# A change to a kernel

A Trainium2 kernel in Tile. Each change is traced through the code before it is run; then its result is given, and at the end why.

## The inputs

From the reference program:

~~~python
D_MODEL = 2048
BATCH = 1
SEQ = 256
DEPTH = 2
N_A = DEPTH // 2
N_B = DEPTH - N_A
POOL_WINDOWS = (2, 4, 8, 16)
N_POOL_GROUPS = len(POOL_WINDOWS)
POOL_GROUP_DIM = D_MODEL // N_POOL_GROUPS
QK_NOPE_DIM = 128
QK_ROPE_DIM = 64
V_HEAD_DIM = 128
N_HEADS = D_MODEL // V_HEAD_DIM
KV_LORA_RANK = D_MODEL // 4
Q_LORA_RANK = ((1536 * D_MODEL // 7168 + 127) // 128) * 128
Q_HEAD_DIM = QK_NOPE_DIM + QK_ROPE_DIM
SM_SCALE = Q_HEAD_DIM ** -0.5
ROPE_THETA = 10000.0
Q_BLOCK = 128
FFN_DIM = ((8 * D_MODEL // 3 + 255) // 256) * 256
N_MOD = 6
EPS = 1e-6
kernel_name = "yoco_pool_mla_adaln_trunk"
_drawn_inputs = setup_inputs
def setup_inputs(seed: int = 0) -> dict:
    key = jax.random.key(seed)
    ks = jax.random.split(key, 32)
    f32 = jnp.float32
    def nrm(k, shape, std):
        return jax.random.normal(k, shape, f32) * std
    def gain(k, shape):
        return 1.0 + 0.02 * jax.random.normal(k, shape, f32)
    D, F, H = D_MODEL, FFN_DIM, N_HEADS
    positions = (jax.random.randint(ks[2], (BATCH, 1), 0, 1024, dtype=jnp.int32)
                 + jnp.arange(SEQ, dtype=jnp.int32)[None, :])
    return {
        "x": nrm(ks[0], (BATCH, SEQ, D), 1.0),
        "c": nrm(ks[1], (BATCH, D), 1.0),
        "positions": positions,
        "mod_w": nrm(ks[3], (DEPTH, D, N_MOD * D), 0.5 * D ** -0.5),
        "mod_b": nrm(ks[4], (DEPTH, N_MOD * D), 0.02),
        "norm_mix": gain(ks[5], (DEPTH, D)),
        "norm_ffn": gain(ks[6], (DEPTH, D)),
        "pool_w": nrm(ks[7], (N_A, N_POOL_GROUPS, POOL_GROUP_DIM, POOL_GROUP_DIM), POOL_GROUP_DIM ** -0.5),
        "pool_scale": gain(ks[8], (N_A, D)),
        "kv_mod_w": nrm(ks[9], (D, 2 * D), 0.5 * D ** -0.5),
        "kv_mod_b": nrm(ks[10], (2 * D,), 0.02),
        "kv_in_norm": gain(ks[11], (D,)),
        "w_dkv": nrm(ks[12], (D, KV_LORA_RANK), D ** -0.5),
        "kv_norm": gain(ks[13], (KV_LORA_RANK,)),
        "w_uk": nrm(ks[14], (KV_LORA_RANK, H * QK_NOPE_DIM), KV_LORA_RANK ** -0.5),
        "w_uv": nrm(ks[15], (KV_LORA_RANK, H * V_HEAD_DIM), KV_LORA_RANK ** -0.5),
        "w_kr": nrm(ks[16], (D, QK_ROPE_DIM), D ** -0.5),
        "w_dq": nrm(ks[17], (N_B, D, Q_LORA_RANK), D ** -0.5),
        "q_norm": gain(ks[18], (N_B, Q_LORA_RANK)),
        "w_uq": nrm(ks[19], (N_B, Q_LORA_RANK, H * Q_HEAD_DIM), Q_LORA_RANK ** -0.5),
        "w_o": nrm(ks[20], (N_B, H * V_HEAD_DIM, D), (H * V_HEAD_DIM) ** -0.5),
        "ffn_gate": nrm(ks[21], (DEPTH, D, F), D ** -0.5),
        "ffn_up": nrm(ks[22], (DEPTH, D, F), D ** -0.5),
        "ffn_down": nrm(ks[23], (DEPTH, F, D), F ** -0.5),
        "final_norm": gain(ks[24], (D,)),
    }
def setup_inputs(seed=0):
    import zlib
    import numpy as np
    out = dict(_drawn_inputs(seed))
    spreads = {}
    factors = {'norm_mix': 8.0,
     'norm_ffn': 6.677,
     'pool_scale': 8.0,
     'kv_mod_b': 8.0,
     'kv_in_norm': 26.648,
     'kv_norm': 33.003,
     'q_norm': 26.88,
     'final_norm': 8.107}
    for name, (base, spread) in spreads.items():
        noise = np.random.default_rng([zlib.crc32(name.encode()), seed]).standard_normal(out[name].shape)
        drawn = base * np.exp(spread * noise) if base else spread * noise
        out[name] = __import__('jax').numpy.asarray(drawn.astype(out[name].dtype))
    for name, factor in factors.items():
        out[name] = (out[name] * factor).astype(out[name].dtype)
    return out
~~~

## The kernel

This version passes the check below.

~~~python
from contextlib import ExitStack, nullcontext
import numpy as np
import concourse.bass as bass
import concourse.tile as tile
from concourse import mybir
from concourse._compat import with_exitstack
F32 = mybir.dt.float32
F32R = mybir.dt.float32r
I32 = mybir.dt.int32
AF = mybir.ActivationFunctionType
ALU = mybir.AluOpType
AX = mybir.AxisListType
P = 128
T = 256
NT = T // P
D = 2048
KD = D // P
CH = 512
ND = D // CH
F = 5632
NF = F // CH
H = 16
NOPE = 128
ROPE = 64
HALF = ROPE // 2
QH = NOPE + ROPE
LORA = 512
KL = LORA // P
SCALE = QH ** -0.5
EPS = 1e-6
WINDOWS = (2, 4, 8, 16)
NEG = -1e30
MAGIC = 12582912.0
C_ID = 0
C_MASK = C_ID + P
C_SWAP = C_MASK + P
C_FREQ = C_SWAP + P
C_SIGN = C_FREQ + 1
C_END = C_SIGN + 1
BAND_W = T + P
FFN_STEPS = "p0 p1 t0 p2 t1 p3 t2 p4 p5 d0 t3 t4 p6 t5 d1 p7 t6 p8 t7 p9 t8 d2 p10 t9 t10 d3".split()
BEGUN = 5
GM_PE = (3, 8, KD - 2, KD - 1)
R_FFN0, R_MLA, R_FFN1 = 0.8, 0.6, 1.0
R_G0, R_G1 = 0, 0
LATE, MLA_LATE = 2, 16
V_C, V_NM, V_NF, V_KVIN, V_KVN, V_QN, V_END = 0, 16, 48, 80, 96, 100, 104
def shape_constants():
    con = np.zeros((P, C_END), np.float32)
    con[:, C_ID:C_ID + P] = np.eye(P, dtype=np.float32)
    q = np.arange(P)
    con[:, C_MASK:C_MASK + P] = np.where(q[None, :] <= q[:, None], 0.0, NEG)
    con[q, C_SWAP + (q ^ HALF)] = 1.0
    freq = (10000.0 ** (-np.arange(0, ROPE, 2, dtype=np.float64) / ROPE)).astype(np.float32)
    con[:, C_FREQ] = freq[q % HALF]
    con[:, C_SIGN] = np.where(q % ROPE < HALF, -1.0, 1.0)
    band = np.zeros((P, len(WINDOWS), BAND_W), np.float32)
    t = np.arange(T)
    for g, w in enumerate(WINDOWS):
        lag = t[None, :] - t[:, None]
        cnt = np.minimum(t + 1, w).astype(np.float32)
        full = np.where((lag >= 0) & (lag < w), np.float32(1.0) / cnt[None, :], np.float32(0.0))
        full = (full - np.eye(T, dtype=np.float32)).astype(np.float32)
        band[:, g, :T] = full[:P]
        band[:, g, T:] = full[P:, P:]
    return con, band.reshape(P, -1)
@with_exitstack
def tile_trunk(ctx: ExitStack, tc: tile.TileContext, a: dict, out: bass.AP):
    nc = tc.nc
    sync, act, dve, pe, pool = nc.sync, nc.scalar, nc.vector, nc.tensor, nc.gpsimd
    const = ctx.enter_context(tc.tile_pool(name="const", bufs=1))
    work = ctx.enter_context(tc.tile_pool(name="work", bufs=1))
    psum = ctx.enter_context(tc.tile_pool(name="psum", bufs=8, space=bass.MemoryType.PSUM))
    n_names = [0]
    def nm(s):
        n_names[0] += 1
        return f"{s}_{n_names[0]}"
    def raw_t(shape, dt=F32):
        return work.tile(shape, dt, tag="raw", bufs=6, name=nm("raw"))
    def hl_t(shape, dt=F32R):
        return work.tile(shape, dt, tag="hl", bufs=6, name=nm("hl"))
    def act_t(shape, dt=F32R):
        return work.tile(shape, dt, tag="act", bufs=8, name=nm("act"))
    def t2k(shape, dt=F32):
        return work.tile(shape, dt, tag="t2k", bufs=7, name=nm("t2k"))
    def small(shape, dt=F32, bufs=4):
        return work.tile(shape, dt, tag="sm", bufs=bufs, name=nm("sm"))
    def ps_t():
        return psum.tile([P, CH], F32, tag="ps", name=nm("ps"))
    con = const.tile([P, C_END], F32, name="con")
    sync.dma_start(con, a["con"])
    ident = con[:, C_ID:C_ID + P]
    mask = con[:, C_MASK:C_MASK + P]
    swap = con[:, C_SWAP:C_SWAP + P]
    ones = const.tile([P, P], F32, name="ones")
    pool.memset(ones, 1.0)
    mhalf = const.tile([P, NT], F32, name="mhalf")
    pool.memset(mhalf, -0.5)
    vrows = t2k([V_END, P])
    sync.dma_start(vrows[V_C:V_C + 16], a["c"].rearrange("b (r q) -> (b r) q", q=P))
    sync.dma_start(vrows[V_NM:V_NM + 32], a["norm_mix"].rearrange("l (r q) -> (l r) q", q=P))
    sync.dma_start(vrows[V_NF:V_NF + 32], a["norm_ffn"].rearrange("l (r q) -> (l r) q", q=P))
    sync.dma_start(vrows[V_KVIN:V_KVIN + 16], a["kv_in_norm"].rearrange("(r q) -> r q", q=P))
    sync.dma_start(vrows[V_KVN:V_KVN + 4], a["kv_norm"].rearrange("(r q) -> r q", q=P))
    sync.dma_start(vrows[V_QN:V_QN + 4], a["q_norm"].rearrange("l (r q) -> (l r) q", q=P))
    vps = ps_t()
    pe.transpose(vps[:, :V_END], vrows, ident[:V_END, :V_END])
    vcol = const.tile([P, V_END], F32, name="vcol")
    dve.tensor_copy(vcol, vps[:, :V_END])
    s_col = const.tile([P, KD], F32, name="s_col")
    act.activation(s_col, vcol[:, V_C:V_C + KD], AF.Silu)
    x = const.tile([P, NT, D], F32, name="x")
    cols = const.tile([P, 10, KD], F32, name="cols")
    class Part:
        def __init__(self, w, b, done):
            self.w, self.b, self.done, self.kt = w, b, done, 0
        def unit(self):
            if self.kt == 0:
                self.acc = work.tile([P, D], F32, tag="acc", bufs=2, name=nm("acc"))
                pool.memset(self.acc, 0.0)
                sync.dma_start(self.acc[0:1, :], self.b)
            r = raw_t([P, D])
            sync.dma_start(r, self.w[self.kt * P:(self.kt + 1) * P, :])
            self.add(r)
            self.kt += 1
            if self.kt == KD:
                self.done(self.acc)
        def add(self, r):
            dve.scalar_tensor_tensor(out=self.acc, in0=r, scalar=s_col[:, self.kt:self.kt + 1],
                                     in1=self.acc, op0=ALU.mult, op1=ALU.add)
    class SharedPart(Part):
        def add(self, r):
            if self.kt == 0:
                self.banks = [ps_t() for _ in range(ND)]
            if self.kt not in GM_PE:
                super().add(r)
                return
            if self.kt == KD - 2:
                for j in range(ND):
                    pe.matmul(self.banks[j], lhsT=ones, rhs=self.acc[:, j * CH:(j + 1) * CH], start=False, stop=False)
            rep = t2k([P, P])
            act.activation(rep, ones, AF.Copy, scale=s_col[:, self.kt:self.kt + 1])
            for j in range(ND):
                pe.matmul(self.banks[j], lhsT=rep, rhs=r[:, j * CH:(j + 1) * CH], start=self.kt == GM_PE[0],
                          stop=self.kt == KD - 1)
    class BlockPart:
        def __init__(self, w, b, col, done, shared):
            self.w, self.b, self.col, self.done, self.shared, self.kt = w, b, col, done, shared, 0
            self.banks = None
        def unit(self):
            pick = slice(self.col, self.col + CH)
            if self.kt == 0:
                self.acc = work.tile([P, 2, CH], F32, tag="acc", bufs=2, name=nm("acc"))
                pool.memset(self.acc, 0.0)
                sync.dma_start(self.acc[0:1], self.b.rearrange("o (i n) -> o i n", i=2)[:, :, pick])
                if self.shared:
                    self.banks = [ps_t() for _ in range(2)]
            r = raw_t([P, 2, 2, CH])
            rows = self.w[self.kt * P:(self.kt + 2) * P, :].rearrange("(k p) (i n) -> p k i n", p=P, i=2)
            for k in range(2):
                sync.dma_start(r[:, k], rows[:, k, :, pick])
            for k in range(2):
                s_ = s_col[:, self.kt + k:self.kt + k + 1]
                if self.shared and k == 1:
                    for i in range(2):
                        pe.matmul(self.banks[i][0:1, :], lhsT=s_, rhs=r[:, k, i, :], start=self.kt == 0,
                                  stop=self.kt == KD - 2)
                else:
                    dve.scalar_tensor_tensor(out=self.acc, in0=r[:, k], scalar=s_, in1=self.acc,
                                             op0=ALU.mult, op1=ALU.add)
            self.kt += 2
            if self.kt == KD:
                self.done(self.acc, self.banks)
    def to_cols(fin):
        def done(acc):
            pt = ps_t()
            for j in range(KD):
                pe.matmul(pt[:, j:j + 1], lhsT=acc[:, j * P:(j + 1) * P], rhs=ones[:, 0:1], start=True, stop=True)
            fin(pt[:, :KD])
        return done
    def shift_to(i):
        return to_cols(lambda pt: dve.tensor_copy(cols[:, i, :], pt))
    def scale_to(i, g):
        return to_cols(lambda pt: dve.scalar_tensor_tensor(
            out=cols[:, i, :], in0=pt, scalar=1.0, in1=vcol[:, g:g + KD], op0=ALU.add, op1=ALU.mult))
    gates = {}
    def gate_to(name):
        def done(acc):
            g = work.tile([P, D], F32, tag="gate", bufs=1, name=nm("gate"))
            for j in range(ND):
                pt = ps_t()
                js = slice(j * CH, (j + 1) * CH)
                pe.matmul(pt, lhsT=ones, rhs=acc[:, js], start=True, stop=True)
                act.activation(g[:, js], pt, AF.Copy)
            gates[name] = g
        return done
    def mod_part(l, i, done):
        cs = slice(i * D, (i + 1) * D)
        return Part(a["mod_w"][l][:, cs], a["mod_b"][l:l + 1, cs], done)
    def kv_part(i, done):
        cs = slice(i * D, (i + 1) * D)
        return Part(a["kv_mod_w"][:, cs], a["kv_mod_b"][None, cs], done)
    C_SM0, C_AM0, C_SF0, C_AF0, C_SKV, C_AKV, C_SM1, C_AM1, C_SF1, C_AF1 = range(10)
    background = []
    def push(part, units=KD):
        background.extend([part] * units)
    def pump(n):
        for _ in range(min(n, len(background))):
            background.pop(0).unit()
    def pump_to(left):
        pump(len(background) - left)
    rate, credit = [0.0], [0.0]
    def tick():
        credit[0] += rate[0]
        while credit[0] >= 1.0:
            credit[0] -= 1.0
            pump(1)
    def split(r, shape):
        tick()
        hi, lo = hl_t(shape), hl_t(shape)
        with tc.high_priority(offset=100):
            act.activation(hi, r, AF.Copy)
        with tc.high_priority(offset=100):
            dve.tensor_tensor(out=lo, in0=r, in1=hi.bitcast(F32), op=ALU.subtract)
        return hi, lo
    early = {}
    def w_unit(src):
        if repr(src) in early:
            return early.pop(repr(src))
        shape = [P, KL, src.shape[1]]
        r = raw_t(shape)
        sync.dma_start(r, src.rearrange("(k p) n -> p k n", p=P))
        return split(r, shape)
    def w_early(src):
        early[repr(src)] = w_unit(src)
    def mm3(dst, sh, sl, wh, wl, first, last):
        pe.matmul(dst, lhsT=sh, rhs=wl, start=first, stop=False)
        pe.matmul(dst, lhsT=sh, rhs=wh, start=False, stop=False)
        pe.matmul(dst, lhsT=sl, rhs=wh, start=False, stop=last)
    def proj_unit(banks, t_, hi, lo, first, last):
        order = [(k, tok) for k in range(KL) for tok in range(NT)]
        if last:
            order.sort(key=lambda o: o[1])
        for k, tok in order:
            ts_ = slice(tok * P, (tok + 1) * P)
            mm3(banks[tok], t_[:, 0, k, ts_], t_[:, 1, k, ts_], hi[:, k, :], lo[:, k, :],
                first and k == 0, last and k == KL - 1)
    def proj(src, tiles):
        banks = [ps_t() for _ in range(NT)]
        for u in range(len(tiles)):
            hi, lo = w_unit(src[u * CH:(u + 1) * CH, :])
            proj_unit(banks, tiles[u], hi, lo, u == 0, u == len(tiles) - 1)
        return banks
    ssq = [None]
    def stat_start():
        ssq[0] = work.tile([P, NT, ND], F32, tag="ssq", bufs=2, name=nm("ssq"))
    def stat_piece(tok, j):
        junk = work.tile([P, CH], mybir.dt.bfloat16, tag="junk", bufs=1, name=nm("junk"))
        act.activation(junk, x[:, tok, j * CH:(j + 1) * CH], AF.Square, accum_out=ssq[0][:, tok, j:j + 1])
    def rsqrt_mean(dst, ss, n):
        v = small([P, NT])
        dve.tensor_scalar(out=v, in0=ss, scalar1=1.0 / n, scalar2=EPS, op0=ALU.mult, op1=ALU.add)
        pool.tensor_tensor(out=dst, in0=v, in1=mhalf, op=ALU.pow)
    def stat_finish():
        with tc.high_priority(offset=2000):
            ss = small([P, NT])
            dve.tensor_reduce(out=ss, in_=ssq[0], axis=AX.X, op=ALU.add)
            rstd = work.tile([P, NT], F32, tag="rstd", bufs=2, name=nm("rstd"))
            rsqrt_mean(rstd, ss, D)
        return rstd
    def scaled(rstd, j):
        pieces = []
        for tok in range(NT):
            xr = t2k([P, CH])
            dve.tensor_scalar(out=xr, in0=x[:, tok, j * CH:(j + 1) * CH], scalar1=rstd[:, tok:tok + 1], scalar2=None,
                              op0=ALU.mult)
            pieces.append(xr)
        return pieces
    def diagonals(rstd):
        dg = t2k([P, NT, P])
        for tok in range(NT):
          with urgent():
            dve.tensor_scalar(out=dg[:, tok, :], in0=ident, scalar1=rstd[:, tok:tok + 1], scalar2=None, op0=ALU.mult)
        return dg
    def modulated(dg, j, targets):
        with urgent() if j == 0 else nullcontext():
            return modulated_(dg, j, targets)
    def modulated_(dg, j, targets):
        tiles = [act_t([P, 2, KL, T]) for _ in targets]
        for h2 in range(2):
            pt = ps_t().rearrange("p (k t) -> p k t", k=2)
            for kk in range(2):
                for tok in range(NT):
                    d0 = j * CH + (2 * h2 + kk) * P
                    pe.matmul(pt[:, kk, tok * P:(tok + 1) * P], lhsT=x[:, tok, d0:d0 + P], rhs=dg[:, tok, :],
                              start=True, stop=True)
            for (ca, cb), t_ in zip(targets, tiles):
                for kk in range(2):
                    k = 2 * h2 + kk
                    scale, bias = (cols[:, i, j * KL + k:j * KL + k + 1] for i in (ca, cb))
                    full = t2k([P, T])
                    act.activation(full, pt[:, kk, :], AF.Identity, scale=scale, bias=bias)
                    act.activation(t_[:, 0, k, :], full, AF.Copy)
                    dve.tensor_tensor(out=t_[:, 1, k, :], in0=full, in1=t_[:, 0, k, :].bitcast(F32), op=ALU.subtract)
        return tiles
    def urgent():
        return tc.high_priority(offset=2000)
    def add_gated(bank, g, tok, j, stat):
        with urgent() if stat else nullcontext():
            add_gated_(bank, g, tok, j, stat)
    def add_gated_(bank, g, tok, j, stat):
        js = slice(j * CH, (j + 1) * CH)
        t_ = t2k([P, CH])
        dve.tensor_tensor(out=t_, in0=bank, in1=g[:, js], op=ALU.mult)
        dve.tensor_tensor(out=x[:, tok, js], in0=x[:, tok, js], in1=t_, op=ALU.add)
        if stat:
            stat_piece(tok, j)
    GATE, UP = range(2)
    def ffn_weights(l):
        return a["ffn_gate"][l], a["ffn_up"][l], a["ffn_down"][l]
    class Begun:
        def __init__(self, w, c, held):
            self.w, self.c, self.held, self.part = w[:, c * CH:(c + 1) * CH], c, held, None
        def block(self, j, t_):
            if not self.held or j == 0:
                self.banks = [ps_t() for _ in range(NT)]
            hi, lo = w_unit(self.w[j * CH:(j + 1) * CH, :])
            ends = not self.held
            proj_unit(self.banks, t_, hi, lo, ends or j == 0, ends or j == ND - 1)
            if not self.held:
                for tok in range(NT):
                    if j == 0:
                        act.activation(self.part[:, tok, :], self.banks[tok], AF.Copy)
                    else:
                        dve.tensor_tensor(out=self.part[:, tok, :], in0=self.banks[tok], in1=self.part[:, tok, :],
                                          op=ALU.add)
        def result(self):
            return [self.banks[tok] if self.held else self.part[:, tok, :] for tok in range(NT)]
    def begin(l, chunks, held):
        begun = {}
        for c in chunks:
            begun[c] = [Begun(w, c, c in held) for w in ffn_weights(l)[:2]]
            if c not in held:
                both = act_t([P, 2, NT, CH], F32)
                for i in range(2):
                    begun[c][i].part = both[:, i]
        return begun
    def ffn(l, hT, gate_name, begun, then, last_piece=None):
        wd = ffn_weights(l)[2]
        mids, nat, groups = {}, {}, [[0, 1, 2], [3, 4, 5], [6, 7, 8], [9, 10]]
        group_end = {g[-1]: g for g in groups}
        def project(c, which):
            if c in begun:
                begun[c][which].block(ND - 1, hT[ND - 1])
                return begun[c][which].result()
            return proj(ffn_weights(l)[which][:, c * CH:(c + 1) * CH], hT)
        def transposed(c):
            m = act_t([P, 2, KL, T])
            for tok in range(NT):
                pt = ps_t()
                for f in range(KL):
                    pe.transpose(pt[:, f * P:(f + 1) * P], nat[c][tok][:, f * P:(f + 1) * P], ident)
                v = pt.rearrange("p (f t) -> p f t", f=KL)
                ts_ = slice(tok * P, (tok + 1) * P)
                act.activation(m[:, 0, :, ts_], v, AF.Copy)
                dve.tensor_tensor(out=m[:, 1, :, ts_], in0=v, in1=m[:, 0, :, ts_].bitcast(F32), op=ALU.subtract)
            mids[c] = m
        def down(g):
            while gate_name not in gates:
                pump(1)
            last = g[-1] == NF - 1
            if last:
                stat_start()
            for j in range(ND):
                js = slice(j * CH, (j + 1) * CH)
                banks = [ps_t() for _ in range(NT)]
                for c in g:
                    hi, lo = w_unit(wd[c * CH:(c + 1) * CH, js])
                    proj_unit(banks, mids[c], hi, lo, c == g[0], c == g[-1])
                if last and j == ND - 1:
                    then()
                for tok in range(NT):
                    add_gated(banks[tok], gates[gate_name], tok, j, last)
                    if last and last_piece:
                        last_piece(tok, j)
        def project_chunk(c):
            gb = project(c, GATE)
            nat[c] = []
            for tok in range(NT):
                sg = t2k([P, CH])
                act.activation(sg, gb[tok], AF.Silu)
                nat[c].append(sg)
            ub = project(c, UP)
            for tok in range(NT):
                dve.tensor_tensor(out=nat[c][tok], in0=ub[tok], in1=nat[c][tok], op=ALU.mult)
        for step in FFN_STEPS:
            {"p": project_chunk, "t": transposed, "d": lambda i: down(groups[i])}[step[0]](int(step[1:]))
        return stat_finish()
    cos_t = const.tile([P, T], F32, name="cos_t")
    sin_t = const.tile([P, T], F32, name="sin_t")
    def rope_tables():
        pos_i = t2k([P, T], I32)
        sync.dma_start(pos_i, a["positions"][0:1, :].to_broadcast([P, T]))
        ang = t2k([P, T])
        dve.tensor_copy(ang, pos_i)
        dve.tensor_scalar(out=ang, in0=ang, scalar1=con[:, C_FREQ:C_FREQ + 1], scalar2=None, op0=ALU.mult)
        two_pi = 2.0 * np.pi
        parts, rest = [], two_pi
        for bits in (4, 11, 19):
            c_ = float(np.floor(rest * 2.0 ** bits) / 2.0 ** bits)
            parts.append(c_)
            rest -= c_
        parts.append(float(rest))
        kk = t2k([P, T])
        for unit in (65536.0, 1.0):
            dve.tensor_scalar(out=kk, in0=ang, scalar1=1.0 / (two_pi * unit), scalar2=MAGIC, op0=ALU.mult, op1=ALU.add)
            dve.tensor_scalar(out=kk, in0=kk, scalar1=MAGIC, scalar2=None, op0=ALU.subtract)
            for c_ in parts:
                dve.scalar_tensor_tensor(out=ang, in0=kk, scalar=-c_ * unit, in1=ang, op0=ALU.mult, op1=ALU.add)
        angc = t2k([P, T])
        dve.tensor_scalar(out=angc, in0=ang, scalar1=float(np.pi / 2), scalar2=None, op0=ALU.add)
        dve.tensor_scalar(out=kk, in0=angc, scalar1=float(np.pi), scalar2=-two_pi, op0=ALU.is_gt, op1=ALU.mult)
        dve.tensor_tensor(out=angc, in0=angc, in1=kk, op=ALU.add)
        for t_ in (ang, angc):
            dve.tensor_scalar(out=t_, in0=t_, scalar1=3.1415925, scalar2=-3.1415925, op0=ALU.min, op1=ALU.max)
        act.activation(cos_t, angc, AF.Sin)
        act.activation(sin_t, ang, AF.Sin)
        dve.tensor_scalar(out=sin_t, in0=sin_t, scalar1=con[:, C_SIGN:C_SIGN + 1], scalar2=None, op0=ALU.mult)
    def rope_start(bank):
        t_ = t2k([P, 2, T])
        act.activation(t_[:, 0, :], bank, AF.Copy)
        return t_
    def rope_end(t_, dsts):
        pt = ps_t()
        pe.matmul(pt[:, :T], lhsT=swap, rhs=t_[:, 0, :], start=True, stop=True)
        dve.tensor_tensor(out=t_[:, 1, :], in0=pt[:, :T], in1=sin_t, op=ALU.mult)
        dve.tensor_tensor(out=t_[:, 0, :], in0=t_[:, 0, :], in1=cos_t, op=ALU.mult)
        for rows, dst in dsts:
            dve.tensor_tensor(out=dst, in0=t_[rows, 0, :], in1=t_[rows, 1, :], op=ALU.add)
    for tok in range(NT):
        sync.dma_start(x[:, tok, :], a["x"][0, tok * P:(tok + 1) * P, :])
    band = hl_t([P, len(WINDOWS), BAND_W], F32)
    sync.dma_start(band, a["band"].rearrange("p (g n) -> p g n", g=len(WINDOWS)))
    psc = hl_t([P, D], F32)
    stat_start()
    for tok in range(NT):
        for j in range(ND):
            stat_piece(tok, j)
    rstd = stat_finish()
    push(mod_part(0, 0, shift_to(C_SM0)))
    push(mod_part(0, 1, scale_to(C_AM0, V_NM)))
    pump(KD)
    flat = hl_t([P, len(WINDOWS), T], F32)
    pooled = [act_t([P, 2, KL, T], F32) for _ in range(2)]
    for g in range(ND):
        pieces = scaled(rstd, g)
        pt = ps_t()
        pe.matmul(pt[:, :T], lhsT=ones, rhs=band[:, g, :T], start=True, stop=False)
        pe.matmul(pt[:, P:T], lhsT=ones, rhs=band[:, g, T:], start=False, stop=True)
        act.activation(flat[:, g, :], pt[:, :T], AF.Copy)
        for h2 in range(2):
            pt = ps_t().rearrange("p (k t) -> p k t", k=2)
            for i in range(2):
                ks = slice((2 * h2 + i) * P, (2 * h2 + i + 1) * P)
                pe.matmul(pt[:, i, :], lhsT=pieces[0][:, ks], rhs=band[:, g, :T], start=True, stop=False)
                pe.matmul(pt[:, i, P:T], lhsT=pieces[1][:, ks], rhs=band[:, g, T:], start=False, stop=True)
            act.activation(pooled[g // 2][:, g % 2, 2 * h2:2 * h2 + 2, :], pt, AF.Copy)
    rope_tables()
    pump(KD)
    wp = []
    for g in range(ND):
        wp.append(act_t([P, KL, CH], F32))
        sync.dma_start(wp[g], a["pool_w"][0, g].rearrange("(k p) n -> p k n", p=P))
    ps_row = t2k([P, CH])
    for j in range(ND):
        sync.dma_start(ps_row[j * 32:j * 32 + 1, :], a["pool_scale"][0:1, j * CH:(j + 1) * CH])
    for j in range(ND):
        pt = ps_t()
        pe.matmul(pt, lhsT=ones[j * 32:j * 32 + 1, :], rhs=ps_row[j * 32:j * 32 + 1, :], start=True, stop=True)
        act.activation(psc[:, j * CH:(j + 1) * CH], pt, AF.Copy)
    cs = slice(2 * D, 3 * D)
    gm = SharedPart(a["mod_w"][0][:, cs], a["mod_b"][0:1, cs], None)
    def gm_done(acc):
        g = work.tile([P, D], F32, tag="gate", bufs=1, name=nm("gate"))
        for j in range(ND):
            js = slice(j * CH, (j + 1) * CH)
            dve.tensor_tensor(out=g[:, js], in0=gm.banks[j], in1=psc[:, js], op=ALU.mult)
        gates["pool"] = g
    gm.done = gm_done
    push(gm)
    y = [act_t([P, D], F32) for _ in range(NT)]
    for g in range(ND):
        d_ = pooled[g // 2][:, g % 2]
        for k in range(KL):
            kt = g * KL + k
            sh = t2k([P, T])
            act.activation(sh, flat[:, g, :], AF.Copy, scale=cols[:, C_SM0, kt:kt + 1])
            dve.scalar_tensor_tensor(out=d_[:, k, :], in0=d_[:, k, :], scalar=cols[:, C_AM0, kt:kt + 1], in1=sh,
                                     op0=ALU.mult, op1=ALU.add)
        for tok in range(NT):
            pt = ps_t()
            for k in range(KL):
                pe.matmul(pt, lhsT=d_[:, k, tok * P:(tok + 1) * P], rhs=wp[g][:, k, :], start=k == 0, stop=k == KL - 1)
            act.activation(y[tok][:, g * CH:(g + 1) * CH], pt, AF.Copy)
        pump(KD // ND)
    stat_start()
    for g in range(ND):
        for tok in range(NT):
            add_gated(y[tok][:, g * CH:(g + 1) * CH], gates["pool"], tok, g, True)
    rstd = stat_finish()
    def sf_block(l, j, cshift, cscale, shared=False):
        def done(acc, banks):
            pt = ps_t()
            rows = []
            if banks:
                for bank in banks:
                    rows.append(t2k([P, CH]))
                    act.activation(rows[-1][0:1, :], bank[0:1, :], AF.Copy)
            for i in range(2):
                for k in range(KL):
                    dst, ks = pt[:, i * KL + k:i * KL + k + 1], slice(k * P, (k + 1) * P)
                    pe.matmul(dst, lhsT=acc[:, i, ks], rhs=ones[:, 0:1], start=True, stop=not rows)
                    if rows:
                        pe.matmul(dst, lhsT=rows[i][0:1, ks], rhs=ones[0:1, 0:1], start=False, stop=True)
            js = slice(j * KL, (j + 1) * KL)
            g0 = V_NF + l * KD + j * KL
            dve.tensor_copy(cols[:, cshift, js], pt[:, :KL])
            dve.scalar_tensor_tensor(out=cols[:, cscale, js], in0=pt[:, KL:2 * KL], scalar=1.0,
                                     in1=vcol[:, g0:g0 + KL], op0=ALU.add, op1=ALU.mult)
        cs = slice(3 * D, 5 * D)
        return BlockPart(a["mod_w"][l][:, cs], a["mod_b"][l:l + 1, cs], j * CH, done, shared)
    def start_ffn(l, rstd, cshift, cscale, late):
        dg = diagonals(rstd)
        begun = begin(l, range(BEGUN), (0,))
        hT = []
        for j in range(ND):
            hT += modulated(dg, j, [(cscale, cshift)])
            if j < ND - 1:
                todo = KD // 2 if j + 1 >= ND - late else 0
                for n, (c, which) in enumerate((c, w) for c in begun for w in (GATE, UP)):
                    begun[c][which].block(j, hT[j])
                    if todo:
                        pump(1)
                        todo -= 1
                pump(todo)
        return hT, begun
    for j in range(ND):
        push(sf_block(0, j, C_SF0, C_AF0, j == 0), KD // 2)
    pump(KD // 2)
    push(mod_part(0, 5, gate_to("ffn0")))
    push(kv_part(0, shift_to(C_SKV)))
    push(kv_part(1, scale_to(C_AKV, V_KVIN)))
    push(mod_part(1, 0, shift_to(C_SM1)))
    push(mod_part(1, 1, scale_to(C_AM1, V_NM + KD)))
    push(mod_part(1, 2, gate_to("mla")))
    for j in range(ND):
        push(sf_block(1, j, C_SF1, C_AF1), KD // 2)
    push(mod_part(1, 5, gate_to("ffn1")))
    L1_MLA, L1_FFN = KD + 2 * KD + KD, LATE * (KD // 2) + KD
    hT, begun = start_ffn(0, rstd, C_SF0, C_AF0, ND - 1)
    rate[0] = R_FFN0
    pump(R_G0)
    def then_attention():
        pump_to(L1_MLA + MLA_LATE)
        rate[0] = 0.0
        for j in range(2):
            w_early(a["w_dkv"][j * CH:(j + 1) * CH, :])
    rstd = ffn(0, hT, "ffn0", begun, then_attention)
    rate[0] = R_MLA
    dg = diagonals(rstd)
    hkv = [modulated(dg, j, [(C_AKV, C_SKV)])[0] for j in range(ND)]
    wkr = raw_t([P, KD, ROPE])
    sync.dma_start(wkr, a["w_kr"].rearrange("(k p) n -> p k n", p=P))
    wkr_h, wkr_l = hl_t([P, KD, 2, ROPE]), hl_t([P, KD, 2, ROPE])
    for i in range(2):
        act.activation(wkr_h[:, :, i, :], wkr, AF.Copy)
        dve.tensor_tensor(out=wkr_l[:, :, i, :], in0=wkr, in1=wkr_h[:, :, i, :].bitcast(F32), op=ALU.subtract)
    ckv = proj(a["w_dkv"], hkv)
    krb = ps_t()
    for k in range(KD):
        th, tl = (hkv[k // KL][:, i, k % KL, :] for i in range(2))
        wh, wl = (w[:, k].rearrange("p i n -> p (i n)") for w in (wkr_h, wkr_l))
        pe.matmul(krb[:, :T], lhsT=wl, rhs=th, start=k == 0, stop=False)
        pe.matmul(krb[:, :T], lhsT=wh, rhs=th, start=False, stop=False)
        pe.matmul(krb[:, :T], lhsT=wh, rhs=tl, start=False, stop=k == KD - 1)
    kr_t = rope_start(krb[:, :T])
    def latent(banks, g):
        ss = small([P, NT])
        for tok in range(NT):
            junk = work.tile([P, CH], mybir.dt.bfloat16, tag="junk", bufs=1, name=nm("junk"))
            act.activation(junk, banks[tok], AF.Square, accum_out=ss[:, tok:tok + 1])
        r = small([P, NT])
        rsqrt_mean(r, ss, LORA)
        t_ = act_t([P, 2, KL, T])
        nat = []
        for tok in range(NT):
            n_ = t2k([P, CH])
            dve.tensor_scalar(out=n_, in0=banks[tok], scalar1=r[:, tok:tok + 1], scalar2=None, op0=ALU.mult)
            nat.append(n_)
        for h2 in range(2):
            pt = ps_t().rearrange("p (k t) -> p k t", k=2)
            for kk in range(2):
                for tok in range(NT):
                    pe.transpose(pt[:, kk, tok * P:(tok + 1) * P],
                                 nat[tok][:, (2 * h2 + kk) * P:(2 * h2 + kk + 1) * P], ident)
            for kk in range(2):
                k = 2 * h2 + kk
                gcol = vcol[:, g + k:g + k + 1]
                act.activation(t_[:, 0, k, :], pt[:, kk, :], AF.Copy, scale=gcol)
                dve.scalar_tensor_tensor(out=t_[:, 1, k, :], in0=pt[:, kk, :], scalar=gcol,
                                         in1=t_[:, 0, k, :].bitcast(F32), op0=ALU.mult, op1=ALU.subtract)
        return t_
    ckvT = latent(ckv, V_KVN)
    KG = 4
    def keys_values(g):
        mem = act_t([P, 2 * KG * T], F32)
        kT = mem[:, :KG * T].rearrange("p (h t) -> p h t", h=KG)
        v = mem[:, KG * T:].rearrange("p (t n) -> p t n", t=NT)
        gs = slice(g * KG * P, (g + 1) * KG * P)
        hi, lo = w_unit(a["w_uk"][:, gs])
        head_T(kT, KG, lambda h, k: hi[:, k, h * P:(h + 1) * P], lambda h, k: lo[:, k, h * P:(h + 1) * P], ckvT)
        vb = proj(a["w_uv"][:, gs], [ckvT])
        for tok in range(NT):
            act.activation(v[:, tok, :], vb[tok], AF.Copy)
        return kT, v
    def head_T(dst, n, wh, wl, t_):
        for h0 in range(0, n, 2):
            pt = ps_t().rearrange("p (h t) -> p h t", h=2)
            for h in range(2):
                for k in range(KL):
                    pe.matmul(pt[:, h, :], lhsT=wl(h0 + h, k), rhs=t_[:, 0, k, :], start=k == 0, stop=False)
                    pe.matmul(pt[:, h, :], lhsT=wh(h0 + h, k), rhs=t_[:, 0, k, :], start=False, stop=False)
                    pe.matmul(pt[:, h, :], lhsT=wh(h0 + h, k), rhs=t_[:, 1, k, :], start=False, stop=k == KL - 1)
            act.activation(dst[:, h0:h0 + 2, :], pt, AF.Copy)
    kv = [keys_values(g) for g in range(H // KG - 1)]
    krT = const.tile([P, 2, T], F32, name="krT")
    pool.memset(krT, 0.0)
    rope_end(kr_t, [(slice(0, ROPE), krT[0:ROPE, 0, :]), (slice(ROPE, P), krT[ROPE:P, 1, :])])
    pump_to(L1_MLA)
    hmx = [modulated(dg, j, [(C_AM1, C_SM1)])[0] for j in range(ND)]
    cq = proj(a["w_dq"][0], hmx)
    kv.append(keys_values(H // KG - 1))
    cqT = latent(cq, V_QN)
    HG = 2
    w_uq = a["w_uq"][0]
    class Heads:
        pass
    def project_heads(g):
        o = Heads()
        n = HG * T
        if g % 2 == 0:
            q_mem[0] = act_t([P, 2, n + T], F32)
        mem = q_mem[0][:, g % 2, :]
        o.qT = mem[:, :n].rearrange("p (h t) -> p h t", h=HG)
        o.qrT = mem[:, n:]
        kT, v = kv[g * HG // KG]
        h0 = g * HG % KG
        o.kT, o.v = kT[:, h0:h0 + HG, :], v[:, :, h0 * P:(h0 + HG) * P]
        rq = raw_t([P, KL, HG * QH])
        sync.dma_start(rq, w_uq[:, g * HG * QH:(g + 1) * HG * QH].rearrange("(k p) n -> p k n", p=P))
        tick()
        q_h, q_l = ([t_[:, :KL * HG * NOPE].rearrange("p (k h n) -> p k h n", k=KL, h=HG),
                     t_[:, KL * HG * NOPE:].rearrange("p (k h n) -> p k h n", k=KL, h=HG)]
                    for t_ in (hl_t([P, KL * HG * QH]), hl_t([P, KL * HG * QH])))
        src = rq.rearrange("p k (h n) -> p k h n", h=HG)
        with tc.high_priority(offset=100):
            for i, ns in ((1, slice(NOPE, QH)), (0, slice(0, NOPE))):
                act.activation(q_h[i], src[:, :, :, ns], AF.Copy)
                dve.tensor_tensor(out=q_l[i], in0=src[:, :, :, ns], in1=q_h[i].bitcast(F32), op=ALU.subtract)
        qb = ps_t()
        for k in range(KL):
            wh, wl = (w[1][:, k].rearrange("p h n -> p (h n)") for w in (q_h, q_l))
            pe.matmul(qb[:, :T], lhsT=wl, rhs=cqT[:, 0, k, :], start=k == 0, stop=False)
            pe.matmul(qb[:, :T], lhsT=wh, rhs=cqT[:, 0, k, :], start=False, stop=False)
            pe.matmul(qb[:, :T], lhsT=wh, rhs=cqT[:, 1, k, :], start=False, stop=k == KL - 1)
        t_ = rope_start(qb[:, :T])
        head_T(o.qT, HG, lambda h, k: q_h[0][:, k, h, :], lambda h, k: q_l[0][:, k, h, :], cqT)
        def finish():
            rope_end(t_, [(slice(0, P), o.qrT)])
        o.finish = finish
        return o
    def probabilities(o, h):
        sp = ps_t()
        kTh, qTh = o.kT[:, h, :], o.qT[:, h, :]
        kr, qr = krT[:, h, :], o.qrT
        pe.matmul(sp[:, 0:P], lhsT=qTh[:, 0:P], rhs=kTh[:, 0:P], start=True, stop=False)
        pe.matmul(sp[:, 0:P], lhsT=qr[:, 0:P], rhs=kr[:, 0:P], start=False, stop=True)
        pe.matmul(sp[:, P:3 * P], lhsT=qTh[:, P:T], rhs=kTh, start=True, stop=False)
        pe.matmul(sp[:, P:3 * P], lhsT=qr[:, P:T], rhs=kr, start=False, stop=True)
        s_ = t2k([P, 3, P])
        act.activation(s_[:, 1, :], sp[:, P:2 * P], AF.Copy, scale=SCALE)
        for b in (0, 2):
            dve.scalar_tensor_tensor(out=s_[:, b, :], in0=sp[:, b * P:(b + 1) * P], scalar=SCALE, in1=mask,
                                     op0=ALU.mult, op1=ALU.add)
        nmx = small([P, 3])
        dve.tensor_reduce(out=nmx, in_=s_, axis=AX.X, op=ALU.max, negate=True)
        dve.tensor_tensor(out=nmx[:, 1:2], in0=nmx[:, 1:2], in1=nmx[:, 2:3], op=ALU.min)
        ls = small([P, NT])
        act.activation(s_[:, 0, :], s_[:, 0, :], AF.Exp, bias=nmx[:, 0:1], accum_out=ls[:, 0:1])
        act.activation(s_[:, 1:3, :], s_[:, 1:3, :], AF.Exp, bias=nmx[:, 1:2], accum_out=ls[:, 1:2])
        rl = small([P, NT])
        dve.reciprocal(rl, ls)
        act.activation(s_[:, 0, :], s_[:, 0, :], AF.Copy, scale=rl[:, 0:1])
        dve.tensor_scalar(out=s_[:, 1:3, :], in0=s_[:, 1:3, :], scalar1=rl[:, 1:2], scalar2=None, op0=ALU.mult)
        return s_
    def turned(s_):
        pp = ps_t()
        for b in range(3):
            pe.transpose(pp[:, b * P:(b + 1) * P], s_[:, b, :], ident)
        pT = t2k([P, 3 * P])
        act.activation(pT, pp[:, :3 * P], AF.Copy)
        return pT
    def weighted(o, pT, ob, h):
        hs = slice(h * P, (h + 1) * P)
        pe.matmul(ob[:, h, :], lhsT=o.v[:, 0, hs], rhs=pT[:, 0:T], start=True, stop=False)
        pe.matmul(ob[:, h, P:T], lhsT=o.v[:, 1, hs], rhs=pT[:, T:3 * P], start=False, stop=True)
    q_mem = [None]
    oT = []
    def output(g, o, probs):
        if g % 2 == 0:
            oT.append(act_t([P, 2, KL, T]))
        ob = ps_t().rearrange("p (h t) -> p h t", h=HG)
        for h in range(HG):
            weighted(o, probs[h], ob, h)
        hs = slice((g % 2) * HG, (g % 2 + 1) * HG)
        act.activation(oT[-1][:, 0, hs, :], ob, AF.Copy)
        dve.tensor_tensor(out=oT[-1][:, 1, hs, :], in0=ob, in1=oT[-1][:, 0, hs, :].bitcast(F32), op=ALU.subtract)
    pairs = H // HG
    heads = [project_heads(g) for g in range(2)]
    for o in heads:
        o.finish()
    late = None
    for g in range(pairs + 1):
        if g < pairs:
            probs = [probabilities(heads[g], h) for h in range(HG)]
        if late:
            turn = [turned(s_) for s_ in late]
        if g + 2 < pairs:
            heads.append(project_heads(g + 2))
        if late:
            output(g - 1, heads[g - 1], turn)
        if g + 2 < pairs:
            heads[-1].finish()
        late = probs
    pump_to(min(len(background), 4 * (KD // 2) + KD))
    stat_start()
    for j in range(ND):
        ob = proj(a["w_o"][0][:, j * CH:(j + 1) * CH], oT)
        if j == ND - 2:
            rate[0] = 0.0
            pump_to(L1_FFN)
        if j == ND - 1:
            for w in ffn_weights(1)[:2]:
                w_early(w[0:CH, 0:CH])
        for tok in range(NT):
            add_gated(ob[tok], gates["mla"], tok, j, True)
    rstd = stat_finish()
    hT, begun = start_ffn(1, rstd, C_SF1, C_AF1, LATE)
    rate[0] = R_FFN1
    pump(R_G1)
    fn = act_t([P, D], F32)
    ends = []
    def last_piece(tok, j):
        js = slice(j * CH, (j + 1) * CH)
        if not ends:
            ends.extend(act_t([P, D], F32) for _ in range(NT))
            sync.dma_start(fn, a["final_norm"][None, :].to_broadcast([P, D]))
        dve.tensor_tensor(out=ends[tok][:, js], in0=x[:, tok, js], in1=fn[:, js], op=ALU.mult)
    rstd = ffn(1, hT, "ffn1", begun, lambda: None, last_piece)
    for tok in range(NT):
        for half in range(2):
            hs = slice(half * D // 2, (half + 1) * D // 2)
            r_ = rstd[:, tok:tok + 1]
            if half == 0:
                act.activation(ends[tok][:, hs], ends[tok][:, hs], AF.Copy, scale=r_)
            else:
                dve.tensor_scalar(out=ends[tok][:, hs], in0=ends[tok][:, hs], scalar1=r_, scalar2=None, op0=ALU.mult)
            sync.dma_start(out[0, tok * P:(tok + 1) * P, hs], ends[tok][:, hs])
_INS = ["x", "c", "positions", "mod_w", "mod_b", "norm_mix", "norm_ffn", "pool_w", "pool_scale", "kv_mod_w", "kv_mod_b",
        "kv_in_norm", "w_dkv", "kv_norm", "w_uk", "w_uv", "w_kr", "w_dq", "q_norm", "w_uq", "w_o", "ffn_gate", "ffn_up",
        "ffn_down", "final_norm"]
def kernel(**inputs):
    import concourse.bacc as bacc
    from concourse.bass_utils import run_bass_kernel_spmd
    nc = bacc.Bacc("TRN2", target_bir_lowering=False, num_devices=1, dynamic_dma_scratch_size=1024)
    con, band = shape_constants()
    arrays, aps = {}, {}
    for name, v in [(n, inputs[n]) for n in _INS] + [("con", con), ("band", band)]:
        v = np.ascontiguousarray(v)
        arrays[f"in_{name}_dram"] = v
        aps[name] = nc.dram_tensor(f"in_{name}_dram", v.shape, mybir.dt.from_np(v.dtype), kind="ExternalInput").ap()
    out = nc.dram_tensor("out_0_dram", (1, T, D), F32, kind="ExternalOutput").ap()
    with tile.TileContext(nc) as tc:
        tile_trunk(tc, aps, out)
    r = run_bass_kernel_spmd(nc, [arrays], core_ids=[0])
    return r.results[0]["out_0_dram"]
~~~

## The check

Each version is built for the chip and then run in the instruction-level simulator with its race detector on. The run must end, and the outputs must be finite and agree with the reference within bounds. A version can fail by a data race, a semaphore race, a deadlock, NaN or inf, wrong values, a read of memory that it has not written, or a refusal by the build. The simulator fills memory that was never written with NaN and refuses most reads of bytes that still belong to an earlier tile. Tile gives a tile its slot at its first write; tiles of one tag take their slots in the order in which the code first writes them, while other ready work may be reordered; a deadlock over slots is found when the kernel is built.

## Change 1, to the kernel above

~~~diff
--- before.py
+++ after.py
@@ -41,9 +41,8 @@
 FFN_STEPS = "p0 p1 t0 p2 t1 p3 t2 p4 p5 d0 t3 t4 p6 t5 d1 p7 t6 p8 t7 p9 t8 d2 p10 t9 t10 d3".split()
 BEGUN = 5
 GM_PE = (3, 8, KD - 2, KD - 1)
-R_FFN0, R_MLA, R_FFN1 = 0.8, 0.6, 1.0
-R_G0, R_G1 = 0, 0
-LATE, MLA_LATE = 2, 16
+G0_UNITS, G1_UNITS = 18, 18
+LATE, MLA_LATE, WO_LATE = 2, 10, 8
 V_C, V_NM, V_NF, V_KVIN, V_KVN, V_QN, V_END = 0, 16, 48, 80, 96, 100, 104
 def shape_constants():
     con = np.zeros((P, C_END), np.float32)
@@ -207,14 +206,17 @@
     def pump(n):
         for _ in range(min(n, len(background))):
             background.pop(0).unit()
-    def pump_to(left):
-        pump(len(background) - left)
-    rate, credit = [0.0], [0.0]
+    rate, credit, goal = [0.0], [0.0], [0]
     def tick():
         credit[0] += rate[0]
         while credit[0] >= 1.0:
             credit[0] -= 1.0
-            pump(1)
+            if len(background) > goal[0]:
+                pump(1)
+    def plan(left, units):
+        pump(len(background) - goal[0])
+        goal[0], credit[0] = left, 0.0
+        rate[0] = (len(background) - left) / units if units else 0.0
     def split(r, shape):
         tick()
         hi, lo = hl_t(shape), hl_t(shape)
@@ -345,7 +347,7 @@
                 for i in range(2):
                     begun[c][i].part = both[:, i]
         return begun
-    def ffn(l, hT, gate_name, begun, then, last_piece=None):
+    def ffn(l, hT, gate_name, begun, after_gate, then, last_piece=None):
         wd = ffn_weights(l)[2]
         mids, nat, groups = {}, {}, [[0, 1, 2], [3, 4, 5], [6, 7, 8], [9, 10]]
         group_end = {g[-1]: g for g in groups}
@@ -365,9 +367,10 @@
                 act.activation(m[:, 0, :, ts_], v, AF.Copy)
                 dve.tensor_tensor(out=m[:, 1, :, ts_], in0=v, in1=m[:, 0, :, ts_].bitcast(F32), op=ALU.subtract)
             mids[c] = m
-        def down(g):
-            while gate_name not in gates:
-                pump(1)
+        def down(i):
+            g = groups[i]
+            if i == 0:
+                plan(*after_gate)
             last = g[-1] == NF - 1
             if last:
                 stat_start()
@@ -394,7 +397,7 @@
             for tok in range(NT):
                 dve.tensor_tensor(out=nat[c][tok], in0=ub[tok], in1=nat[c][tok], op=ALU.mult)
         for step in FFN_STEPS:
-            {"p": project_chunk, "t": transposed, "d": lambda i: down(groups[i])}[step[0]](int(step[1:]))
+            {"p": project_chunk, "t": transposed, "d": down}[step[0]](int(step[1:]))
         return stat_finish()
     cos_t = const.tile([P, T], F32, name="cos_t")
     sin_t = const.tile([P, T], F32, name="sin_t")
@@ -556,17 +559,16 @@
     for j in range(ND):
         push(sf_block(1, j, C_SF1, C_AF1), KD // 2)
     push(mod_part(1, 5, gate_to("ffn1")))
-    L1_MLA, L1_FFN = KD + 2 * KD + KD, LATE * (KD // 2) + KD
+    n_ffn1, n_blocks, n_mix = KD, KD // 2, KD
+    n_late = n_ffn1 + LATE * n_blocks
+    n_all = n_ffn1 + ND * n_blocks + n_mix
     hT, begun = start_ffn(0, rstd, C_SF0, C_AF0, ND - 1)
-    rate[0] = R_FFN0
-    pump(R_G0)
+    plan(n_all + 4 * KD, G0_UNITS)
     def then_attention():
-        pump_to(L1_MLA + MLA_LATE)
-        rate[0] = 0.0
+        plan(n_all + MLA_LATE, 0)
         for j in range(2):
             w_early(a["w_dkv"][j * CH:(j + 1) * CH, :])
-    rstd = ffn(0, hT, "ffn0", begun, then_attention)
-    rate[0] = R_MLA
+    rstd = ffn(0, hT, "ffn0", begun, (n_all + MLA_LATE, 82), then_attention)
     dg = diagonals(rstd)
     hkv = [modulated(dg, j, [(C_AKV, C_SKV)])[0] for j in range(ND)]
     wkr = raw_t([P, KD, ROPE])
@@ -636,7 +638,7 @@
     krT = const.tile([P, 2, T], F32, name="krT")
     pool.memset(krT, 0.0)
     rope_end(kr_t, [(slice(0, ROPE), krT[0:ROPE, 0, :]), (slice(ROPE, P), krT[ROPE:P, 1, :])])
-    pump_to(L1_MLA)
+    plan(n_all - n_mix - WO_LATE, 14)
     hmx = [modulated(dg, j, [(C_AM1, C_SM1)])[0] for j in range(ND)]
     cq = proj(a["w_dq"][0], hmx)
     kv.append(keys_values(H // KG - 1))
@@ -742,13 +744,12 @@
         if g + 2 < pairs:
             heads[-1].finish()
         late = probs
-    pump_to(min(len(background), 4 * (KD // 2) + KD))
+    plan(n_late, 14)
     stat_start()
     for j in range(ND):
         ob = proj(a["w_o"][0][:, j * CH:(j + 1) * CH], oT)
         if j == ND - 2:
-            rate[0] = 0.0
-            pump_to(L1_FFN)
+            plan(n_late, 0)
         if j == ND - 1:
             for w in ffn_weights(1)[:2]:
                 w_early(w[0:CH, 0:CH])
@@ -756,8 +757,7 @@
             add_gated(ob[tok], gates["mla"], tok, j, True)
     rstd = stat_finish()
     hT, begun = start_ffn(1, rstd, C_SF1, C_AF1, LATE)
-    rate[0] = R_FFN1
-    pump(R_G1)
+    plan(0, G1_UNITS)
     fn = act_t([P, D], F32)
     ends = []
     def last_piece(tok, j):
@@ -766,7 +766,7 @@
             ends.extend(act_t([P, D], F32) for _ in range(NT))
             sync.dma_start(fn, a["final_norm"][None, :].to_broadcast([P, D]))
         dve.tensor_tensor(out=ends[tok][:, js], in0=x[:, tok, js], in1=fn[:, js], op=ALU.mult)
-    rstd = ffn(1, hT, "ffn1", begun, lambda: None, last_piece)
+    rstd = ffn(1, hT, "ffn1", begun, (0, 0), lambda: None, last_piece)
     for tok in range(NT):
         for half in range(2):
             hs = slice(half * D // 2, (half + 1) * D // 2)
~~~

### Trace

1. The diff, hunk by hunk:
 - Constants: `R_*`, `R_G*` go; `G0_UNITS, G1_UNITS = 18, 18`, `MLA_LATE` 16 to 10, `WO_LATE = 8`.
 - `pump_to` goes; `goal = [0]` is added, `tick` stops at `goal[0]`, and `plan(left, units)` is new. These decide when `Part.unit` runs (tags `raw`, `acc`, `ps`, `gate`).
 - `ffn` takes `after_gate`; `down` takes an index, calls `plan(*after_gate)` at index 0, and loses `while gate_name not in gates: pump(1)`.
 - The step table passes `down` directly.
 - Counts `n_ffn1`, `n_blocks`, `n_mix`, `n_late`, `n_all` replace `L1_*`; `plan` is called after `start_ffn(0)`.
 - `plan` replaces `pump_to` before `hmx`, before and inside the `w_o` loop, and after `start_ffn(1)`.
 - The last `ffn` call gains `(0, 0)`.
 No tile shape, dtype or operand changes.

2. Constants and names. `R_FFN0`, `R_MLA`, `R_FFN1`, `R_G0`, `R_G1`, `pump_to`, `L1_MLA` and `L1_FFN` each had uses, and every use is removed by a hunk. `G0_UNITS`, `G1_UNITS` and `WO_LATE` are defined at module level. `group_end` was unused and remains. This place closes.

3. Length of `background` at the first `plan`. The two opening mod parts (32 units) are drained by two `pump(KD)`. `gm` pushes 16, and four `pump(KD // ND)` drain 16. Four `sf_block(0, j)` push 32 and `pump(KD // 2)` takes 8, leaving 24. The pushes that follow are ffn0 gate 16, kv 16+16, mod(1,0) 16, mod(1,1) 16, mla gate 16, four `sf_block(1, j)` 32, ffn1 gate 16: 144. The total is 168. `start_ffn(0, ..., ND - 1)` has `todo = 8` for j = 0, 1, 2, so 24 units go, and 144 remain. The first unit still queued is the ffn0 gate.

4. What does the first `plan(n_all + 4 * KD, G0_UNITS)` do? `n_all` = 16 + 32 + 16 = 64, so `left` = 128. The first line is `pump(len(background) - goal[0])`. Is `goal[0]` set earlier? Only `plan` writes it, and this is its first call, so it is the initial 0. The line is therefore `pump(144)`, and `pump` runs `min(144, 144)` units. The whole queue is traced here, not the 16 units of the ffn0 gate spread over 18 splits. In the previous version `pump(R_G0)` was `pump(0)` at this place.
 Then `goal[0] = 128` and `rate[0] = (0 - 128) / 18`, about -7.1. `tick` makes `credit` negative, so the `while` never runs.

5. Later trips. At d0, `plan(74, 82)` pumps `0 - 128`; `range(-128)` is empty. Every later `plan` likewise pumps a non-positive count or nothing. The names `gates["ffn0"]`, `gates["mla"]`, `gates["ffn1"]` all exist by then, so the removed `while` leaves no KeyError. The `cols` columns are written earlier than before, each into its own index, so values are not disturbed. The question is slots.

6. Gate slots. `gate_to` takes `work.tile([P, D], F32, tag="gate", bufs=1)`. In step 4's drain, three gates are traced in a row: ffn0, mla, ffn1. All readers of the ffn0 gate are `add_gated(banks[tok], gates[gate_name], ...)` in `down`, which is traced after the drain, through d3. So the single slot is released only after d3. The first write of the mla gate, `act.activation(g[:, js], pt, AF.Copy)`, must wait for that. Can d0 to d3 run first, as other ready work? That depends on the pools they share with the drained units.

7. PSUM slots, 8 banks of tag `ps`. `begin(l, range(BEGUN), (0,))` holds chunk 0: GATE and UP, `NT` = 2 banks each, 4 banks, first written at j = 0 in `start_ffn`. They are read only when p0 runs `block(ND - 1, ...)` and the Silu and multiply, all traced after the drain. The mla `done` writes four `pt` by matmul (`lhsT=ones, rhs=acc[:, js]`), and the reader of each is the ACT copy stalled in step 6. Thus 4 + 4 = 8 banks are taken. The ffn0 gate, shift and scale banks before them drain normally; their copies have free targets.

8. The next `ps` tile in code order is the `pt` of `sf_block(1, 0)` in `done`. It finds no bank until p0 frees the held four. Can p0 pass it? p0 needs no new bank for chunk 0, but `w_unit` needs a `raw` tile (`bufs=6`), and `raw` tiles are first written in code order. Before it come the raws of `sf_block(1, 0..3)` and of the ffn1 gate.
 `sf_block(1, 0)` and `(1, 1)` each hold an `acc` (`bufs=2`) whose readers are the matmuls into the missing `pt`. The `acc` of `sf_block(1, 2)` cannot be memset, so its `scalar_tensor_tensor` cannot run. That block wants 8 raws; six are loaded and kept, and the seventh waits. The raw of p0's `block(ND - 1, ...)` stands behind them all, so it never loads.
 Cycle: p0 waits for `raw`, `raw` for `acc`, `acc` for `ps`, `ps` for p0's held banks or for the mla gate copies, and those copies for d3, which follows p0.

9. Does a luckier schedule escape, for example if p0's weights were somehow loaded? The ffn1 gate then writes four more `pt` whose copies wait for the gate slot behind mla's. Mla's four and ffn1's four are all 8 banks, while `down`'s `banks = [ps_t() for _ in range(NT)]` come later in the same tag's order. d0 never gets a bank, so the ffn0 gate is never released. Priority cannot help, since first writes within a tag keep code order.

10. Remaining places. `hT` for all four j is traced before the drain inside `start_ffn`, so it does not matter to the cycle. The `early` dictionary entries are consumed as before; `then_attention` with `plan(74, 0)` divides by nothing because of `if units else 0.0`. `(0, 0)` for the last ffn is equally safe. No engine or memory operand is new.

11. Weighing. No wrong value, unwritten read or illegal operand is introduced by the counts, since all data are produced before use in code order. The failure is certain on every schedule: the initial `goal[0] = 0` makes the first `plan` drain all 144 units, which puts the mla and ffn1 gates into a one-slot tag ahead of the ffn0 gate's readers, with PSUM and `raw` slots trapped behind. The forecast is a deadlock over slots, found when the kernel is built.

Verdict before the run: it deadlocks (chance of passing: 3 in 100).

### Result

The version deadlocked.

~~~text
DeadlockException: Deadlock detected!
Tile gate_491_2361 (needed by I-2364, InstActivation from kernel.py::193) is waiting for a slot of tag 'gate' of pool 'work' (bufs=1); all of that tag's slots are held by gate_397_2021.
Tile acc_516_2482 (needed by I-2483, InstMemset from kernel.py::153) is waiting for a slot of tag 'acc' of pool 'work' (bufs=2); all of that tag's slots are held by acc_496_2374, acc_506_2428.
Tile ps_505_2417 (needed by I-2418, InstMatmult from kernel.py::525) is waiting for a slot of tag 'ps' of pool 'psum' (bufs=8); all of that tag's slots are held by ps_187_727, ps_188_728, ps_194_767, ps_195_768, ps_492_2362, ps_493_2365, ps_494_2368, ps_495_2371.
Tile raw_523_2515 (needed by I-2516, InstDMACopy from kernel.py::160) is waiting for a slot of tag 'raw' of pool 'work' (bufs=6); all of that tag's slots are held by raw_517_2485, raw_518_2490, raw_519_2495, raw_520_2500, raw_521_2505, raw_522_2510.
If the tiles on a line above must be live at the same time, raise bufs= for their tag or give some of them another tag.
  line 793, in kernel: with tile.TileContext(nc) as tc:
~~~

## Trying a fix

Step 4 names the unset `goal[0]`; steps 6 to 8 match the message: `gate_491` behind `gate_397`, `acc_516`, `ps_505`, `raw_523`. The first `plan` needs a goal of 144. A second goal is missing: MLA's last 10 units need `plan(n_all, 8)`, or `hmx` reads unwritten `C_AM1`.

~~~diff
--- before.py
+++ after.py
@@ -564,4 +564,5 @@
     n_all = n_ffn1 + ND * n_blocks + n_mix
     hT, begun = start_ffn(0, rstd, C_SF0, C_AF0, ND - 1)
+    goal[0] = len(background)
     plan(n_all + 4 * KD, G0_UNITS)
     def then_attention():
@@ -570,4 +571,5 @@
             w_early(a["w_dkv"][j * CH:(j + 1) * CH, :])
     rstd = ffn(0, hT, "ffn0", begun, (n_all + MLA_LATE, 82), then_attention)
+    plan(n_all, 8)
     dg = diagonals(rstd)
     hkv = [modulated(dg, j, [(C_AKV, C_SKV)])[0] for j in range(ND)]
~~~

The first `plan` now drains nothing, and its 16 gate units end by d0. The queue then stops at 128, 74, 64, 40 and 32, so the mla gate follows d3 and `C_AM1` is complete before `hmx`. Eight splits lie between `ffn(0)` and `hmx`. The remaining risk is slot order while `sf_block(1, 0)` runs among the heads; it adds one `ps` tile and no `t2k`, so a pass is likely. Chance of passing: 88 in 100.

The patched version passed the check.

The pass confirms the two lines together; neither was run alone, and the patched version was not run on a chip. The patch cures the fault and keeps the change's pacing, with no added order and nothing given up. "The first `plan` needs a goal of 144" is too narrow: any goal of at least 144 drains nothing. A large initial value in `goal` would serve as well.

## Why change 1 failed

The deciding rule, in the check's text, is that tiles of one tag are first written in code order, so the mla gate, in a tag with `bufs=1`, waits for d3, and the `raw` tile that p0 needs cannot be written ahead of the earlier `raw` tiles trapped behind that gate. Before the change, `pump(R_G0)` was `pump(0)`, and the rate of 0.8 left 61 units at the end of d3, so the mla gate, whose tile is taken when 48 are left, came behind the ffn0 gate's use.

The second fault was hidden by the full drain. A producer has to be traced before its reader, or the reader, where no earlier code wrote those bytes, as with `C_AM1` here, takes memory that nothing has written. Before the change `pump_to(L1_MLA)` stood before `hmx` and made sure that at most 64 units were left. The `plan` there pumps only to the previous target, which without `plan(n_all, 8)` is still 74.

On a chip. The build stops while the instructions are being ordered, so no program exists and nothing reaches a chip.

The trace in hindsight. Step 4 decided it: `pump(144)` from the initial `goal[0] = 0`; steps 6 to 8 gave the four waits that the message lists. Recounted: 168 queued before `start_ffn`, 24 run inside it, 144 left; `n_all` = 64, `left` = 128.

Step 1's "`plan` replaces `pump_to`" holds before `hmx` and before and inside the `w_o` loop. It is false after `start_ffn(1)`, where `plan(0, G1_UNITS)` replaces `rate[0] = R_FFN1` and `pump(R_G1)`, and it leaves out the `pump_to` replaced in `then_attention`.

Step 5's "Every later `plan` likewise pumps a non-positive count or nothing" and step 11's "all data are produced before use in code order" hold for the failing version because the queue is emptied first. Once the drain is cured, the units before `hmx` need their own target, as the patched version gives them. Step 9's luckier schedule was a supposition and was not run.

To carry over. When a pacing helper first drains to the previous target, check the value that target has before the first call, and at each reader check that the previous target already covers its producers. Count how many tiles of a tag a call traces ahead of the readers of that tag's earlier tiles, compare the count with `bufs`, and see whether those readers need slots of other tags that the waiting work holds.
